# A change to a kernel

A Trainium2 kernel in raw Bass. Each change is traced through the code before it is run; then its result is given, and at the end why.

## The inputs

From the reference program:

~~~python
D_MODEL = 1024
BATCH = 1
SEQ = 512
DEPTH = 1
DEC_BATCH = 1
DEC_SEQ = 64
PAST_LEN = 1024
CHUNK = 64
N_META = 16
POOL_W = D_MODEL // 2
POOL_WINDOWS = (2, 4, 8, 16)
N_POOL_GROUPS = len(POOL_WINDOWS)
POOL_GC = POOL_W // N_POOL_GROUPS
POOL_STATE = max(POOL_WINDOWS) - 1
SB_HEADS = 8
SB_HEAD_DIM = 64
ATTN_W = SB_HEADS * SB_HEAD_DIM
QBLOCK = 128
D_FF = 4 * D_MODEL
IN_W = POOL_W + 3 * ATTN_W + 2 * D_MODEL
LN_EPS = 1e-5
ALPHA = (2.0 * DEPTH) ** 0.25
BETA_INIT = (8.0 * DEPTH) ** -0.25
SB_SCALE = SB_HEAD_DIM ** -0.5
kernel_name = "hybrid_pool_stickbreak_streaming_step"
_drawn_inputs = setup_inputs
def setup_inputs(seed: int = 0) -> dict:
    key = jax.random.key(seed)
    ks = jax.random.split(key, 24)
    def nrm(k, shape, scale):
        return jax.random.normal(k, shape, jnp.float32) * scale
    return {
        "x_prompt": nrm(ks[0], (BATCH, SEQ, D_MODEL), 1.0),
        "x_sample": nrm(ks[1], (DEC_BATCH, DEC_SEQ, D_MODEL), 1.0),
        "cache_k": nrm(ks[2], (DEPTH, DEC_BATCH, PAST_LEN, SB_HEADS, SB_HEAD_DIM), 1.0),
        "cache_v": nrm(ks[3], (DEPTH, DEC_BATCH, PAST_LEN, SB_HEADS, SB_HEAD_DIM), 1.0),
        "state_pool": nrm(ks[4], (DEPTH, DEC_BATCH, POOL_STATE, POOL_W), 1.0),
        "meta": nrm(ks[5], (N_META, D_MODEL), 1.0),
        "ln_in_g": 1.0 + nrm(ks[6], (D_MODEL,), 0.05),
        "ln_in_b": nrm(ks[7], (D_MODEL,), 0.02),
        "w_in": nrm(ks[8], (DEPTH, D_MODEL, IN_W), D_MODEL ** -0.5),
        "b_in": nrm(ks[9], (DEPTH, IN_W), 0.02),
        "w_pool_grp": nrm(ks[10], (DEPTH, N_POOL_GROUPS, POOL_GC, POOL_GC), POOL_GC ** -0.5),
        "pool_scale": 1.0 + nrm(ks[11], (DEPTH, POOL_W), 0.1),
        "w_br_pool": nrm(ks[12], (DEPTH, POOL_W, D_MODEL), POOL_W ** -0.5 * BETA_INIT),
        "w_br_attn": nrm(ks[13], (DEPTH, ATTN_W, D_MODEL), ATTN_W ** -0.5 * BETA_INIT),
        "w_out": nrm(ks[14], (DEPTH, D_MODEL, D_MODEL), D_MODEL ** -0.5 * BETA_INIT),
        "b_out": nrm(ks[15], (DEPTH, D_MODEL), 0.02),
        "ln1_g": 1.0 + nrm(ks[16], (DEPTH, D_MODEL), 0.05),
        "ln1_b": nrm(ks[17], (DEPTH, D_MODEL), 0.02),
        "w_mlp1": nrm(ks[18], (DEPTH, D_MODEL, D_FF), D_MODEL ** -0.5 * BETA_INIT),
        "b_mlp1": nrm(ks[19], (DEPTH, D_FF), 0.02),
        "w_mlp2": nrm(ks[20], (DEPTH, D_FF, D_MODEL), D_FF ** -0.5 * BETA_INIT),
        "b_mlp2": nrm(ks[21], (DEPTH, D_MODEL), 0.02),
        "ln2_g": 1.0 + nrm(ks[22], (DEPTH, D_MODEL), 0.05),
        "ln2_b": nrm(ks[23], (DEPTH, D_MODEL), 0.02),
    }
def setup_inputs(seed=0):
    import zlib
    import numpy as np
    out = dict(_drawn_inputs(seed))
    spreads = {}
    factors = {'cache_k': 8.0,
     'cache_v': 3.957,
     'state_pool': 4.142,
     'ln_in_b': 2.737,
     'pool_scale': 3.919,
     'b_out': 3.435,
     'ln1_b': 2.84,
     'b_mlp1': 6.828,
     'b_mlp2': 3.356,
     'ln2_b': 2.912}
    for name, (base, spread) in spreads.items():
        noise = np.random.default_rng([zlib.crc32(name.encode()), seed]).standard_normal(out[name].shape)
        drawn = base * np.exp(spread * noise) if base else spread * noise
        out[name] = __import__('jax').numpy.asarray(drawn.astype(out[name].dtype))
    for name, factor in factors.items():
        out[name] = (out[name] * factor).astype(out[name].dtype)
    return out
~~~

## The kernel

This version passes the check below. Parts that the changes do not touch are left out, as marked.

~~~python
from contextlib import ExitStack
import concourse.bass as bass
from concourse import mybir
F32 = mybir.dt.float32
F32R = mybir.dt.float32r
BF16 = mybir.dt.bfloat16
ALU = mybir.AluOpType
ACT = mybir.ActivationFunctionType
P = 128
D_MODEL, META, SEQ, DEC, PAST = 1024, 16, 512, 64, 1024
HEADS, HD = 8, 64
ATTN_W, POOL_W, D_FF = HEADS * HD, 512, 4096
POOL_WINDOWS = (2, 4, 8, 16)
STATE = max(POOL_WINDOWS) - 1
T = META + SEQ + DEC
TA = SEQ + DEC
HT, HA = T // 2, TA // 2
KC = D_MODEL // P
PAIRS = HEADS // 2
ALPHA = 2.0 ** 0.25
SB_SCALE = HD ** -0.5
LN_EPS = 1e-5
NEG = -1.0e30
BANK = 512
EXP_AND_LN, SIGMOIDS = 6, 2
UNIT = KC * P
U_K, U_Q, U_V, U_U, U_GATE, U_BR, U_OUT = 0, 4, 8, 12, 16, 32, 40
U_MLP1, U_MLP2 = (48, 80), (64, 96)
UNITS = 112
RAW, SPLIT = 4, 2
N_K, N_Q, N_U, N_GATE, N_BR, N_OUT = 0, 4, 8, 12, 28, 36
N_MLP1, N_MLP2 = (44, 68), (60, 84)
FH = D_FF // P // 2
V_BIN, V_PSCALE, V_BOUT = 0, 32, 36
V_LNIN_G, V_LNIN_B, V_LN1_G, V_LN1_B, V_LN2_G, V_LN2_B = 44, 52, 60, 68, 76, 84
V_B1, V_B2, V_COUNT = 92, 124, 132
C_U, C_Q, C_K, C_GATE = 0, 4, 8, 16
# ... lines 38 to 59 left out
LAG = 4
SHIFT_AFTER = ((), (), (0,), (1, 2), (3, 4), (5,))
# ... lines 62 to 64 left out
    at = 0
# ... lines 66 to 69 left out
def encoder_step(nc, x, wstream, vecs_d, bv_d, kc_d, vc_d, state_d, wpool_d, y_out, k_out, v_out, s_out):
    with ExitStack() as ctx:
        base = 16512
        def sb(name, shape, dt, at):
            return nc.alloc_sbuf_tensor_at(name, [P] + shape, dt, offset=base + 4 * at)
        def sem(name):
            return ctx.enter_context(nc.semaphore(name))
        raw = sb("raw", [RAW, UNIT], F32, 0)
        whi = sb("whi", [SPLIT, UNIT], F32R, 4096)
        wlo = sb("wlo", [SPLIT, UNIT], F32R, 6144)
        h_hi = sb("h_hi", [KC, T], F32R, 8192)
        h_lo = sb("h_lo", [KC, T], F32R, 12928)
# ... lines 82 to 92 left out
        b1_now = sb("b1_now", [4], F32, 19224)
        wpool = sb("wpool", [4, P], F32, 19232)
        A0 = 19744
# ... lines 96 to 109 left out
        inv_d = sb("inv_d", [P], F32, A0 + 32832)
        pool_hi = sb("pool_hi", [4, TA], F32R, A0 + 9216)
        pool_lo = sb("pool_lo", [4, TA], F32R, A0 + 11520)
        mix_hi = sb("mix_hi", [KC, TA], F32R, A0 + 13824)
        mix_lo = sb("mix_lo", [KC, TA], F32R, A0 + 23360)
        br_a = sb("br_a", [2, HA], F32, A0 + 29000)
# ... lines 116 to 123 stand in the diff
        small = ctx.enter_context(nc.psum_tensor("small", [P, BANK], F32))
        zf = z[:, :, :].rearrange("p b n -> p (b n)")
        vecs_in, bv_in, wpool_in = sem("vecs_in"), sem("bv_in"), sem("wpool_in")
        kc_in, vc_in, state_in = sem("kc_in"), sem("vc_in"), sem("state_in")
        x_in = [[sem(f"x_in{h}_{k}") for k in range(KC // 2)] for h in range(2)]
        unit_in = [sem(f"unit_in{s}") for s in range(RAW)]
        hi_split, lo_split = sem("hi_split"), sem("lo_split")
        half_done, unit_done = sem("half_done"), sem("unit_done")
        bank_free = [sem("bank_free0"), sem("bank_free1")]
# ... lines 133 to 138 left out
        sphi_done, splo_done, run_done, tri_done, w_done, pv_done = (
            sem("sphi_done"), sem("splo_done"), sem("run_done"), sem("tri_done"), sem("w_done"), sem("pv_done"))
        attn_hi_done, attn_lo_done = sem("attn_hi_done"), sem("attn_lo_done")
        win_done, ust_done, pooled = sem("win_done"), sem("ust_done"), sem("pooled")
        pool_mm, pool_scaled, pool_hi_done, pool_lo_done = (
            sem("pool_mm"), sem("pool_scaled"), sem("pool_hi_done"), sem("pool_lo_done"))
# ... lines 145 to 151 stand in the diff
            def __init__(self, name, width, r_at, tmp_at, g, b, col, direct, by_dve, sq_slots=2):
                self.w, self.hw, self.g, self.b, self.col = width, width // 2, g, b, col
                self.direct, self.by_dve = direct, by_dve
                self.r = sb(name + "_r", [KC, width], F32, A0 + r_at)
                t = [sb(f"{name}_{s}", [n, width], F32, A0 + tmp_at + o * width)
# ... lines 157 to 165 left out
                self.s = {s: sem(f"{name}_{s}") for s in names}
                self.half_d = [sem(f"{name}_half_d{h}") for h in range(2)] if name == "ln_in" else None
                last = KC - direct
                self.terms = last if direct else KC // 2
                self.per = {"half_sq": last, "terms": self.terms, "msq": 1, "mean": 1, "var": 2, "guess": 3, "rstd": 2,
                            "scaled": KC, "hi": KC, "lo": KC, "centred_v": by_dve[0], "centred_g": KC - by_dve[0]}
# ... lines 172 to 179 stand in the diff
            def cols(self, h):
                return slice(h * self.hw, (h + 1) * self.hw)
            def shift_bank(self, h):
                return z[:, 2, 0:self.hw] if h == 0 else small[:, 0:self.hw]
            def mean_bank(self, h):
                return z[:, h, 0:self.hw]
            def sq_bank(self, h):
# ... lines 187 to 197 stand in the diff
        def _(sp):
            def load_unit(q4, j, first=False):
                if not first:
                    sp.wait_ge(lo_split, (q4 - 1) * RAW + j + 1)
                sp.dma_start(raw[:, j, :], wstream[q4 * RAW + j]).then_inc(unit_in[j], 16)
# ... lines 203 to 228 left out
        def _(pe):
            def split_ready(q4, j):
                pe.wait_ge(lo_split, 4 * q4 + j + 1)
            def product(out, j, k, hi, lo, first, last):
                w_h, w_l = whi[:, j % SPLIT, bass.ts(k, P)], wlo[:, j % SPLIT, bass.ts(k, P)]
# ... lines 234 to 236 left out
            def linear(q4, j, n, hi, lo, col, hw, chunk0=0, chunk_ready=None, part=(True, True)):
                split_ready(q4, j)
                opens, closes = part
                def free(h):
# ... lines 241 to 280 left out
            def norm_shift(ln, h):
                pe.matmul(ln.shift_bank(h), inv_d[:, :], ln.r[:, 0, ln.cols(h)], start=True, stop=True)\
                    .then_inc(ln.s["shift_mm"], 1)
# ... lines 284 to 483 left out
            pe.wait_ge(attn_lo_done, 2 + HEADS - 1)
            branch_attn(0, 0)
            branch_attn(0, 1)
            for m in range(1, 8):
# ... lines 488 to 508 stand in the diff
                def mlp2(it, units=4):
                    for j in range(units):
                        pe.wait_ge(f_lo_done, 2 * FH * s + FH * (j % 2 + 1))
                        linear(U_MLP2[s] // 4 + it, j, N_MLP2[s] + 2 * it + j // 2, f_hi, f_lo, 0, HA,
                               chunk0=KC * (j % 2), part=(j % 2 == 0, j % 2 == 1))
# ... lines 514 to 543 left out
        def _(act):
            def apart():
                act.wait_ge(consts, 1)
            def split(q4, j):
                act.wait_ge(unit_in[j], 16 * (q4 + 1))
# ... lines 549 to 554 stand in the diff
                act.add_instruction(mybir.InstLoadActFuncSet(
                    name=nc.get_next_instruction_name(), act_func_set_id=table_set, engine=act.engine))
            def square_chunk(ln, k, par):
                act.wait_ge(ln.s["d"], k + 1)
                if not isinstance(k, int):
                    act.wait_ge(ln.s["sumsq"], k - 1)
                elif k >= 2:
                    act.wait_ge(ln.s["sumsq"], max(k - 2, 1))
                nc.scalar.activation(ln.sq[:, par, :], ln.r[:, bass.ds(k, 1), :], ACT.Square)\
                    .then_inc(ln.s["sq"], 1)
            def square_half(ln, k, h):
                i = k - ln.direct
                act.wait_ge(*ln.d_ready(h, i))
                slot = k if ln is ln_in else k % 2
                if ln is not ln_in:
                    act.wait_ge(ln.s["sumsq"], k - 2)
                nc.scalar.activation(ln.sq[:, slot, ln.cols(h)], ln.r[:, k, ln.cols(h)], ACT.Square)\
                    .then_inc(ln.s["half_sq"], 1)
            def mean_out(ln, h):
                act.wait_ge(*ln.count("terms", h, ln.terms))
                nc.scalar.activation(ln.var[:, 0, ln.cols(h)], ln.mean_bank(h), ACT.Square)\
                    .then_inc(ln.s["msq"], 1)
                nc.scalar.activation(ln.mean[:, 0, ln.cols(h)], ln.mean_bank(h), ACT.Copy)\
                    .then_inc(ln.s["mean"], 1)
            def root(ln, h):
                c = ln.cols(h)
                rstd = ln.rstd[:, 0, c]
                act.wait_ge(*ln.count("var", h, 2))
                nc.scalar.activation(rstd, ln.var[:, 0, c], ACT.Ln).then_inc(ln.s["guess"], 1)
                act.wait_ge(*ln.count("guess", h, 1))
                nc.scalar.activation(rstd, rstd, ACT.Exp, scale=-0.5).then_inc(ln.s["guess"], 1)
                act.wait_ge(*ln.count("guess", h, 2))
                nc.scalar.activation(ln.sumsq[:, 0, c], rstd, ACT.Square).then_inc(ln.s["guess"], 1)
            def norm_hi(ln, k, h):
                act.wait_ge(*ln.count("scaled", h, k + 1))
                c = ln.cols(h)
                out = ln.r[:, k, c] if ln is ln2 else h_hi[:, k, ln.col + c.start:ln.col + c.stop]
                nc.scalar.activation(out, ln.r[:, k, c], ACT.Identity, bias=vec(ln.b + k))\
                    .then_inc(ln.s["hi"], 1)
# ... lines 594 to 695 left out
            def after_half(u, h):
                if h:
                    split((u + 2) // 4, (u + 2) % 4)
                elif u < U_GATE:
                    m = u - U_U
                    act.wait_ge(half_done, N_U + m + 1)
                    nc.scalar.activation(u_t[:, m, 0:HT], lin[:, 0, 0:HT], ACT.Identity,
                                         bias=vec(V_BIN + C_U + m)).then_inc(bank_free[0], 1)
                else:
                    m = u - U_GATE
                    act.wait_ge(half_done, N_GATE + m + 1)
                    nc.scalar.activation(gates[:, m // KC, m % KC, 0:HA], lin[:, 0, 0:HA], ACT.Identity,
                                         bias=vec(V_BIN + C_GATE + m)).then_inc(bank_free[0], 1)
# ... lines 709 to 724 left out
                    after_half(u, h)
                head_out_hi(i)
            act.wait_ge(v_stored, 32)
            use_tables(SIGMOIDS)
# ... lines 729 to 734 stand in the diff
                    split_next(U_BR // 4 + m // 4, m % 4)
                for h in range(2):
                    act.wait_ge(br_summed, 2 * m + h + 1)
                    nc.scalar.activation(mix_hi[:, m, h * HA:(h + 1) * HA], br_a[:, h, :], ACT.Copy)\
# ... lines 739 to 803 stand in the diff
                        if h == 0:
                            act.wait_ge(f_lo_done, 2 * (FH * s + c))
                            act.wait_ge(half_done, N_MLP1[s] + c + 1)
                        else:
                            act.wait_ge(unit_done, U_MLP1[s] + c + 1)
                        nc.scalar.activation(relu_t[:, h, :], lin[:, h, 0:HA], ACT.Relu,
                                             bias=b1_now[:, j:j + 1]).then_inc(bank_free[h], 1)
                        act.wait_ge(bank_free[h], N_MLP1[s] + c + 1)
                        apart()
# ... lines 813 to 820 stand in the diff
                    with act.Fori(0, 4) as it:
                        for j in range(4):
                            m = 2 * it + j // 2
                            split_next(U_MLP2[0] // 4 + it, j)
                            if j % 2:
                                act.wait_ge(half_done, N_MLP2[0] + m + 1)
# ... lines 827 to 862 left out
        def _(dve):
            tt = nc.vector.tensor_tensor
            stt = nc.vector.scalar_tensor_tensor
            def split(q4, j):
                dve.wait_ge(hi_split, 4 * q4 + j + 1)
                tt(wlo[:, j % SPLIT, :], raw[:, j, :], whi[:, j % SPLIT, :].bitcast(F32), ALU.subtract)\
# ... lines 869 to 874 stand in the diff
                                        ALU.mult).then_inc(ln.s["shift"], 1)
            def shifted(ln, k):
                tt(ln.r[:, bass.ds(k, 1), :], ln.r[:, bass.ds(k, 1), :], ln.shift[:, 0:1, :], ALU.subtract)\
                    .then_inc(ln.s["d"], 1)
# ... lines 879 to 881 left out
            def variance(ln, h):
                c = ln.cols(h)
                dve.wait_ge(*ln.count("msq", h, 1))
                nc.vector.scalar_tensor_tensor(out=ln.var[:, 0, c], in0=ln.sq_bank(h), scalar=LN_EPS,
                                               in1=ln.var[:, 0, c], op0=ALU.add, op1=ALU.subtract)\
                    .then_inc(ln.s["var"], 1)
                dve.wait_ge(*ln.count("var", h, 1))
                nc.vector.tensor_scalar(ln.var[:, 0, c], ln.var[:, 0, c], LN_EPS, None, ALU.max)\
                    .then_inc(ln.s["var"], 1)
            def centre(ln, h):
                c = ln.cols(h)
                if ln.by_dve[h]:
                    dve.wait_ge(*ln.count("mean", h, 1))
                for k in range(ln.by_dve[h]):
                    tt(ln.r[:, k, c], ln.r[:, k, c], ln.mean[:, 0, c], ALU.subtract)\
                        .then_inc(ln.s["centred_v"], 1)
            def inverse(ln, h):
                c = ln.cols(h)
                dve.wait_ge(*ln.count("guess", h, 3))
                stt(out=ln.sumsq[:, 0, c], in0=ln.var[:, 0, c], scalar=-0.5, in1=ln.sumsq[:, 0, c],
                    op0=ALU.mult, op1=ALU.mult).then_inc(ln.s["rstd"], 1)
                dve.wait_ge(*ln.count("rstd", h, 1))
                stt(out=ln.rstd[:, 0, c], in0=ln.sumsq[:, 0, c], scalar=1.5, in1=ln.rstd[:, 0, c],
                    op0=ALU.add, op1=ALU.mult).then_inc(ln.s["rstd"], 1)
                dve.wait_ge(*ln.count("rstd", h, 2))
# ... lines 907 to 914 left out
            def norm_lo(ln, k, h):
                c = ln.cols(h)
                cc = slice(ln.col + c.start, ln.col + c.stop)
# ... lines 918 to 920 left out
            def scale_half(ln, h, between=None):
                for k in range(KC):
                    norm_scale(ln, k, h)
                    if ln is not ln2 and k:
                        norm_lo(ln, k - 1, h)
                    if between is not None:
                        between(k)
                if ln is not ln2:
                    norm_lo(ln, KC - 1, h)
# ... lines 930 to 1071 left out
            for i in range(ITEMS):
# ... lines 1073 to 1085 left out
                if i == ITEMS - 1:
                    pool_lo_part(0, slice(0, SEQ), u_t[:, :, META:UP])
                    pool_lo_part(1, slice(SEQ, TA), u_t[:, :, UP + STATE:UT])
                for u, h in AFTER[i]:
                    after_half(u, h)
                head_out_lo(i)
                if ITEMS - 5 <= i <= ITEMS - 3:
# ... lines 1093 to 1098 stand in the diff
                    dve.wait_ge(half_done, N_BR + m + 1) if h == 0 else dve.wait_ge(unit_done, U_BR + m + 1)
                    dve.wait_ge(sig_done, 2 * m + 2)
                    if m:
                        dve.wait_ge(mix_lo_done, 2 * m + h - 1)
                    tt(br_a[:, h, :], lin[:, h, 0:HA], gates[:, 0, m, cols], ALU.mult)
                    tt(br_b[:, h, :], xo[:, h, 0:HA], gates[:, 1, m, cols], ALU.mult).then_inc(bank_free[h], 1)
                    dve.wait_ge(bank_free[h], N_BR + m + 1)
                    tt(br_a[:, h, :], br_a[:, h, :], br_b[:, h, :], ALU.add).then_inc(br_summed, 1)
                    if h == 0 and m:
                        split_next(U_BR // 4 + m // 4, m % 4)
# ... lines 1109 to 1185 stand in the diff
                        dve.wait_ge(bank_free[h], N_MLP1[s] + c + 1)
                        tt(relu_sq[:, h, :], relu_t[:, h, :], relu_t[:, h, :], ALU.mult).then_inc(f_sq_done, 1)
                        dve.wait_ge(f_sq_done, 2 * (FH * s + c) + h + 1)
                        dve.wait_ge(f_hi_done, 2 * (FH * s + c) + h + 1)
                        cols = slice(h * HA, (h + 1) * HA)
# ... lines 1191 to 1198 stand in the diff
                    with dve.Fori(0, 4) as it:
                        for j in range(4):
                            m = 2 * it + j // 2
                            split_next(U_MLP2[0] // 4 + it, j)
# ... lines 1203 to 1212 left out
                else:
                    dve.wait_ge(ln2_added, 2 * KC)
                    U4 = U_MLP2[1] // 4
                    def add_half(it, m, h):
# ... lines 1217 to 1220 left out
                        cols = slice(h * HA, (h + 1) * HA)
# ... lines 1222 to 1231 left out
                    nc.vector.tensor_copy(ln2.var[:, 0, 0:1], ln2.r[:, 0, TA - 1:TA]).then_inc(ln2.s["res"], 1)
# ... lines 1233 to 1269 left out
        def _(pool):
            nc.gpsimd.memset(inv_d[:, :], 1.0 / D_MODEL).then_inc(made, 1)
            def centre(ln, h, first=0, stop=KC):
                pool.wait_ge(*ln.count("mean", h, 1))
                c = ln.cols(h)
                for k in range(max(first, ln.by_dve[h]), stop):
                    nc.gpsimd.tensor_tensor(ln.r[:, k, c], ln.r[:, k, c], ln.mean[:, 0, c], ALU.subtract)\
                        .then_inc(ln.s["centred_g"], 1)
            def lo_part(u):
                pool.wait_ge(hi_split, u + 1)
                nc.gpsimd.tensor_tensor(wlo[:, u % SPLIT, :], raw[:, u % RAW, :],
                                        whi[:, u % SPLIT, :].bitcast(F32), ALU.subtract).then_inc(lo_split, 1)
# ... lines 1282 to 1334 left out
            done = 2
# ... lines 1336 to 1358 left out
            def add_chunk(ln, k, par):
                pool.wait_ge(ln.s["d"], k + 1)
                first = isinstance(k, int) and k == 1
                if not first:
                    pool.wait_ge(ln.s["sum"], k - 1)
                nc.gpsimd.tensor_tensor(ln.sum[:, 0:1, :], ln.r[:, 0:1, :] if first else ln.sum[:, 0:1, :],
                                        ln.r[:, bass.ds(k, 1), :], ALU.add).then_inc(ln.s["sum"], 1)
                pool.wait_ge(ln.s["sq"], k + 1)
                if not first:
# ... lines 1368 to 1381 stand in the diff
            centre(ln2, 1)
def kernel(**inputs):
    import numpy as np
    import concourse.bacc as bacc
# ... lines 1386 to 1399 left out
    cols = [a["b_in"][0], a["pool_scale"][0], a["b_out"][0], a["ln_in_g"], a["ln_in_b"], a["ln1_g"][0],
# ... lines 1401 to 1424 left out
~~~

## The check

Each version is built for the chip and then run in the instruction-level simulator with its race detector on. The run must end, and the outputs must be finite and agree with the reference within bounds. A version can fail by a data race, a semaphore race, a deadlock, NaN or inf, wrong values, a read of memory that it has not written, or a refusal by the build. The simulator fills memory that was never written with NaN and refuses most reads of bytes that still belong to an earlier tile.

## Change 1, to the kernel above

~~~diff
--- before.py
+++ after.py
@@ -116,8 +116,17 @@
         br_b = sb("br_b", [2, HA], F32, A0 + 29576)
         f_hi = sb("f_hi", [FH, TA], F32R, A0 + 4608)
         f_lo = sb("f_lo", [FH, TA], F32R, A0 + 13824)
-        relu_t = sb("relu_t", [2, HA], F32, A0 + 29000)
-        relu_sq = sb("relu_sq", [2, HA], F32, A0 + 29576)
+        relu_t = sb("relu_t", [2, HA], F32, 17664)
+        relu_sq = sb("relu_sq", [2, HA], F32, 18240)
+        stay_hi = [sb(f"stay_hi{i}", [2, UNIT], F32R, A0 + at) for i, at in enumerate((4608, 9216, 18432))]
+        stay_lo = [sb(f"stay_lo{i}", [2, UNIT], F32R, A0 + at + 2 * UNIT) for i, at in enumerate((4608, 9216, 18432))]
+        r1 = sb("r1", [KC, TA], F32, A0)
+        sum1, sumsq1, var1, rstd1, mean1 = (
+            sb(name, [TA], F32, A0 + 27968 + i * TA)
+            for i, name in enumerate(("sum1", "sumsq1", "var1", "rstd1", "mean1")))
+        sq1 = sb("sq1", [2, TA], F32, A0 + 27968 + 5 * TA)
+        first_r = sb("first_r", [TA], F32R, A0 + 27968 + 7 * TA)
+        ones_r = sb("ones_r", [P], F32R, A0 + 32576)
         z = ctx.enter_context(nc.psum_tensor("z", [P, 3, BANK], F32))
         xo = ctx.enter_context(nc.psum_tensor("xo", [P, 2, BANK], F32))
         lin = ctx.enter_context(nc.psum_tensor("lin", [P, 2, BANK], F32))
@@ -145,7 +154,14 @@
         sig_done, br_summed, mix_hi_done, mix_lo_done = (
             sem("sig_done"), sem("br_summed"), sem("mix_hi_done"), sem("mix_lo_done"))
         shift1_done, pair_added, pair_sq_added = sem("shift1_done"), sem("pair_added"), sem("pair_sq_added")
-        hi_added, prepared = sem("hi_added"), sem("prepared")
+        n1_prep1, n1_prep, n1_first, n1_shift, n1_d0 = (
+            sem("n1_prep1"), sem("n1_prep"), sem("n1_first"), sem("n1_shift"), sem("n1_d0"))
+        n1_sq, n1_sum, n1_sumsq, n1_terms = sem("n1_sq"), sem("n1_sum"), sem("n1_sumsq"), sem("n1_terms")
+        n1_msq, n1_mean, n1_var, n1_guess, n1_rstd = (
+            sem("n1_msq"), sem("n1_mean"), sem("n1_var"), sem("n1_guess"), sem("n1_rstd"))
+        n1_centred_v, n1_centred_g, n1_scaled, n1_hi, n1_lo = (
+            sem("n1_centred_v"), sem("n1_centred_g"), sem("n1_scaled"), sem("n1_hi"), sem("n1_lo"))
+        ones_made = sem("ones_made")
         b1_loaded, ln2_added = sem("b1_loaded"), sem("ln2_added")
         f_hi_done, f_sq_done, f_lo_done = sem("f_hi_done"), sem("f_sq_done"), sem("f_lo_done")
         class Norm:
@@ -172,8 +188,6 @@
             def count(self, name, h, n):
                 return self.s[name], h * self.per[name] + n
             def d_ready(self, h, i):
-                if self is ln1:
-                    return bank_free[i], N_OUT + 6 + h + 1
                 if self is ln2:
                     return bank_free[h], N_MLP2[1] + 8
                 return self.half_d[h], i + 1
@@ -187,11 +201,31 @@
                 return xo[:, h, 0:self.hw]
         ln_in = Norm("ln_in", T, 18752, 23488, V_LNIN_G, V_LNIN_B, 0, 0, (3, 0), KC)
         pair_sum = (ln_in.sum, ln_in.sumsq, sb("pair_sum2", [1, T], F32, A0 + 23488 + 14 * T))
-        ln1 = Norm("ln1", TA, 0, 4608, V_LN1_G, V_LN1_B, META, 6, (0, 0))
         ln2 = Norm("ln2", TA, 0, 23040, V_LN2_G, V_LN2_B, META, 7, (0, 0))
         block = ctx.enter_context(nc.Block())
         def vec(col):
             return vecs[:, bass.ds(col, 1)]
+        BY_DVE1 = 4
+        def half(h):
+            return slice(h * HA, (h + 1) * HA)
+        def out_home(m):
+            if m < 2:
+                return whi[:, m, :], wlo[:, m, :]
+            return stay_hi[m // 2 - 1][:, m % 2, :], stay_lo[m // 2 - 1][:, m % 2, :]
+        def mlp1_home(j):
+            if j < 2:
+                return whi[:, j, :], wlo[:, j, :]
+            return stay_hi[1][:, j - 2, :], stay_lo[1][:, j - 2, :]
+        def r1_ready(m, h):
+            if m == 0:
+                return n1_d0, h + 1
+            return bank_free[m % 2], N_OUT + 4 * h + m // 2 + 1
+        def r1_mean(h):
+            return z[:, h, 0:HA]
+        def r1_sq(h):
+            return xo[:, h, 0:HA]
+        def r1_shift(h):
+            return z[:, 2, 0:HA] if h == 0 else small[:, 0:HA]
         def v_bank(t):
             return xo[:, t, :] if t < 2 else lin[:, t - 2, :] if t < 4 else small[:, :]
         @block.sync
@@ -488,21 +522,73 @@
                 for h in range(2):
                     branch_pool(m, h)
                     branch_attn(m, h)
-            for m in range(6):
-                linear(U_OUT // 4 + m // 4, m % 4, N_OUT + m, mix_hi, mix_lo, 0, HA,
-                       chunk_ready=(lambda k, h: pe.wait_ge(mix_lo_done, 2 * k + h + 1)) if m == 0 else None)
-                if m == 1:
-                    pe.wait_ge(ln1.s["res"], 1)
-                    norm_shift(ln1, 0)
-                    norm_shift(ln1, 1)
-            linear_pair(U_OUT + 6, N_OUT + 6, mix_hi, mix_lo, 0, HA, between=lambda: norm_sums(ln1, 0))
-            norm_sums(ln1, 1)
+            def kept(out, home, k, hi, lo, first, last):
+                w_h, w_l = home[0][:, bass.ts(k, P)], home[1][:, bass.ts(k, P)]
+                pe.matmul(out, w_h, hi, start=first, stop=False)
+                pe.matmul(out, w_h, lo, start=False, stop=False)
+                return pe.matmul(out, w_l, hi, start=False, stop=last)
+            def r1_sums(h):
+                pe.wait_ge(n1_sum, 7 * (h + 1))
+                pe.matmul(r1_mean(h), inv_d[:, :], sum1[:, half(h)], start=True, stop=True)
+                pe.wait_ge(n1_sumsq, 7 * (h + 1))
+                pe.matmul(r1_sq(h), inv_d[:, :], sumsq1[:, half(h)], start=True, stop=True).then_inc(n1_terms, 1)
+            def out_pass(h):
+                c = half(h)
+                for m in range(KC):
+                    bank = lin[:, m % 2, 0:HA]
+                    if h == 0:
+                        pe.wait_ge(lo_split, U_OUT + m + 1)
+                    pe.wait_ge(bank_free[m % 2], N_OUT + 4 * h + m // 2)
+                    for k in range(KC):
+                        if m == 0:
+                            pe.wait_ge(mix_lo_done, 2 * k + h + 1)
+                        last = kept(bank, out_home(m), k, mix_hi[:, k, c], mix_lo[:, k, c], k == 0,
+                                    m == 0 and k == KC - 1)
+                    if m:
+                        if m == 1:
+                            pe.wait_ge(ones_made, 1)
+                            pe.wait_ge(n1_first, h + 1)
+                        last = pe.matmul(bank, ones_r[:, :], first_r[:, c], start=False, stop=True)
+                    last.then_inc(unit_done if h else half_done, 1)
+                    if m == 1:
+                        pe.matmul(r1_shift(h), ones_r[:, :], first_r[:, c], start=True, stop=True)\
+                            .then_inc(n1_shift, 1)
+                    if h == 1 and m == 0:
+                        r1_sums(0)
+            out_pass(0)
+            out_pass(1)
+            def mlp1_kept(j, h, k):
+                c = slice(META + h * HA, META + (h + 1) * HA)
+                return kept(lin[:, j % 2, 0:HA], mlp1_home(j), k, h_hi[:, k, c], h_lo[:, k, c], k == 0, k == KC - 1)
+            for j in range(4):
+                pe.wait_ge(lo_split, U_MLP1[0] + j + 1)
+                pe.wait_ge(bank_free[j % 2], N_MLP1[0] + j // 2)
+                for k in range(KC):
+                    if j == 0:
+                        pe.wait_ge(n1_lo, k + 1)
+                    last = mlp1_kept(j, 0, k)
+                last.then_inc(half_done, 1)
+                if j == 0:
+                    r1_sums(1)
+            for k in range(KC + LAG):
+                if k < KC:
+                    if k == 0:
+                        pe.wait_ge(bank_free[0], N_MLP1[0] + 2)
+                    pe.wait_ge(n1_lo, KC + k + 1)
+                    last = mlp1_kept(0, 1, k)
+                    if k == KC - 1:
+                        last.then_inc(unit_done, 1)
+                if k >= LAG:
+                    if k == LAG:
+                        pe.wait_ge(bank_free[1], N_MLP1[0] + 2)
+                    last = mlp1_kept(1, 1, k - LAG)
+            last.then_inc(unit_done, 1)
+            for j in range(2, 4):
+                pe.wait_ge(bank_free[j % 2], N_MLP1[0] + 3)
+                for k in range(KC):
+                    last = mlp1_kept(j, 1, k)
+                last.then_inc(unit_done, 1)
             for s in range(2):
-                if s == 0:
-                    linear_pair(U_MLP1[0], N_MLP1[0], h_hi, h_lo, META, HA,
-                                chunk_ready=lambda k, h: pe.wait_ge(*ln1.count("lo", h, k + 1)))
-                    for j in range(2, 4):
-                        linear(U_MLP1[0] // 4, j, N_MLP1[0] + j, h_hi, h_lo, META, HA)
                 with pe.Fori(1 - s, FH // 4) as it:
                     for j in range(4):
                         linear(U_MLP1[s] // 4 + it, j, N_MLP1[s] + 4 * it + j, h_hi, h_lo, META, HA)
@@ -549,6 +635,10 @@
                 if not (isinstance(q4, int) and 4 * q4 + j < SPLIT):
                     act.wait_ge(unit_done, 4 * q4 + j - 1)
                 nc.scalar.activation(whi[:, j % SPLIT, :], raw[:, j, :], ACT.Copy).then_inc(hi_split, 1)
+            def split_kept(u, home, free):
+                act.wait_ge(unit_in[u % RAW], 16 * (u // RAW + 1))
+                act.wait_ge(unit_done, free)
+                nc.scalar.activation(home[0], raw[:, u % RAW, :], ACT.Copy).then_inc(hi_split, 1)
             def split_next(q4, j):
                 split(q4 + (j + 1) // 4, (j + 1) % 4)
             def use_tables(table_set):
@@ -729,6 +819,11 @@
             def gate(m):
                 for g in range(2):
                     nc.scalar.activation(gates[:, g, m, :], gates[:, g, m, :], ACT.Sigmoid).then_inc(sig_done, 1)
+            def residual_hi(m):
+                act.wait_ge(bank_free[0], N_BR + m + 1)
+                act.wait_ge(bank_free[1], N_BR + m + 1)
+                nc.scalar.activation(r1[:, m, :], h_hi[:, m, META:T].bitcast(F32), ACT.Identity,
+                                     bias=vec(V_BOUT + m), scale=ALPHA).then_inc(n1_prep1, 1)
             gate(0)
             for m in range(8):
                 if m:
@@ -739,65 +834,109 @@
                         .then_inc(mix_hi_done, 1)
                     if h == 0 and m < 7:
                         gate(m + 1)
+                if m:
+                    residual_hi(m - 1)
             use_tables(EXP_AND_LN)
-            def out_half(m, h, bank):
-                nc.scalar.activation(ln1.r[:, m, ln1.cols(h)], lin[:, bank, 0:HA], ACT.Identity,
-                                     bias=vec(V_BOUT + m)).then_inc(bank_free[bank], 1)
-            for m in range(6):
-                split_next(U_OUT // 4 + m // 4, m % 4)
-                act.wait_ge(half_done, N_OUT + m + 1)
-                out_half(m, 0, 0)
-                for k in SHIFT_AFTER[m - 1] if m else ():
-                    square_chunk(ln1, k, k % 2)
-                act.wait_ge(unit_done, U_OUT + m + 1)
-                out_half(m, 1, 1)
-            split(U_OUT // 4 + 1, 3)
-            square_chunk(ln1, 5, 1)
-            square_half(ln1, 6, 0)
-            square_half(ln1, 7, 0)
-            mean_out(ln1, 0)
-            root(ln1, 0)
-            split(U_MLP1[0] // 4, 0)
-            square_half(ln1, 6, 1)
-            for k in range(KC):
-                norm_hi(ln1, k, 0)
-                if k == 1:
-                    square_half(ln1, 7, 1)
-                    split(U_MLP1[0] // 4, 1)
-                if k == 4:
-                    mean_out(ln1, 1)
-                if k == 5:
-                    root(ln1, 1)
+            def split_out(m):
+                if m >= 2:
+                    act.wait_ge(bank_free[0], N_OUT)
+                    act.wait_ge(bank_free[1], N_OUT)
+                split_kept(U_OUT + m, out_home(m), U_OUT - 1 + min(m, 1))
+            def first_chunk(h):
+                act.wait_ge(bank_free[0], N_OUT + 4 * h + 1)
+                nc.scalar.activation(first_r[:, half(h)], r1[:, 0, half(h)], ACT.Copy, scale=-1.0)\
+                    .then_inc(n1_first, 1)
+            def square1(m, h):
+                act.wait_ge(*r1_ready(m, h))
+                if m >= 2:
+                    act.wait_ge(n1_sumsq, 7 * h + max(m - 2, 1))
+                nc.scalar.activation(sq1[:, m % 2, half(h)], r1[:, m, half(h)], ACT.Square).then_inc(n1_sq, 1)
+            def mean1_out(h):
+                act.wait_ge(n1_terms, h + 1)
+                nc.scalar.activation(var1[:, half(h)], r1_mean(h), ACT.Square).then_inc(n1_msq, 1)
+                nc.scalar.activation(mean1[:, half(h)], r1_mean(h), ACT.Copy).then_inc(n1_mean, 1)
+            def root1(h):
+                c = half(h)
+                act.wait_ge(n1_var, 2 * h + 2)
+                nc.scalar.activation(rstd1[:, c], var1[:, c], ACT.Ln).then_inc(n1_guess, 1)
+                act.wait_ge(n1_guess, 3 * h + 1)
+                nc.scalar.activation(rstd1[:, c], rstd1[:, c], ACT.Exp, scale=-0.5).then_inc(n1_guess, 1)
+                act.wait_ge(n1_guess, 3 * h + 2)
+                nc.scalar.activation(sumsq1[:, c], rstd1[:, c], ACT.Square).then_inc(n1_guess, 1)
+            def norm1_hi(k, h):
+                act.wait_ge(n1_scaled, KC * h + k + 1)
+                nc.scalar.activation(h_hi[:, k, META + h * HA:META + (h + 1) * HA], r1[:, k, half(h)], ACT.Identity,
+                                     bias=vec(V_LN1_B + k)).then_inc(n1_hi, 1)
+            def split_mlp1(j):
+                split_kept(U_MLP1[0] + j, mlp1_home(j), U_OUT + (1, 2, 5, 6)[j])
+            residual_hi(7)
+            split_out(1)
+            split_out(2)
+            first_chunk(0)
+            for m in range(1, 8):
+                if m + 2 < KC:
+                    split_out(m + 2)
+                square1(m - 1, 0)
+            square1(7, 0)
+            split_mlp1(0)
+            first_chunk(1)
+            mean1_out(0)
+            root1(0)
+            split_mlp1(1)
+            norm1_hi(0, 0)
+            square1(0, 1)
+            norm1_hi(1, 0)
+            norm1_hi(2, 0)
+            square1(1, 1)
+            norm1_hi(3, 0)
+            norm1_hi(4, 0)
+            square1(2, 1)
+            norm1_hi(5, 0)
+            norm1_hi(6, 0)
+            square1(3, 1)
+            norm1_hi(7, 0)
+            split_mlp1(2)
+            square1(4, 1)
+            split_mlp1(3)
+            square1(5, 1)
+            square1(6, 1)
+            square1(7, 1)
             def load_b1(col):
                 nc.scalar.activation(b1_now[:, :], vecs[:, bass.ds(col, 4)], ACT.Copy).then_inc(b1_loaded, 1)
-            def hidden_tile(e, h):
+            def hidden_tile(j, h):
+                i, e = 4 * h + j, j % 2
                 if h:
-                    act.wait_ge(f_lo_done, e + 1)
-                    act.wait_ge(unit_done, U_MLP1[0] + e + 1)
+                    act.wait_ge(unit_done, U_MLP1[0] + j + 1)
                 else:
-                    act.wait_ge(half_done, N_MLP1[0] + e + 1)
+                    act.wait_ge(half_done, N_MLP1[0] + j + 1)
+                if i >= 2:
+                    act.wait_ge(f_lo_done, i - 1)
                 nc.scalar.activation(relu_t[:, e, :], lin[:, e, 0:HA], ACT.Relu,
-                                     bias=b1_now[:, e:e + 1]).then_inc(bank_free[e], 1)
-                act.wait_ge(bank_free[e], N_MLP1[0] + h + 1)
-                nc.scalar.activation(f_hi[:, e, h * HA:(h + 1) * HA], relu_t[:, e, :],
-                                     ACT.Square).then_inc(f_hi_done, 1)
+                                     bias=b1_now[:, j:j + 1]).then_inc(bank_free[e], 1)
+                act.wait_ge(bank_free[e], N_MLP1[0] + i // 2 + 1)
+                nc.scalar.activation(f_hi[:, j, half(h)], relu_t[:, e, :], ACT.Square).then_inc(f_hi_done, 1)
             load_b1(V_B1)
             act.wait_ge(b1_loaded, 1)
-            for k in range(KC):
-                norm_hi(ln1, k, 1)
-                if k == 1:
-                    hidden_tile(0, 0)
-                if k == 4:
-                    hidden_tile(1, 0)
-            split(U_MLP1[0] // 4, 2)
+            hidden_tile(0, 0)
+            mean1_out(1)
+            root1(1)
+            hidden_tile(1, 0)
+            for k in range(3):
+                norm1_hi(k, 1)
+            hidden_tile(2, 0)
+            for k in range(3, 6):
+                norm1_hi(k, 1)
+            hidden_tile(3, 0)
+            for k in range(6, 8):
+                norm1_hi(k, 1)
             hidden_tile(0, 1)
-            hidden_tile(1, 1)
+            split(U_MLP1[0] // 4 + 1, 0)
+            for j in range(1, 4):
+                hidden_tile(j, 1)
             def hidden(s, it):
-                first = isinstance(it, int)
-                if not first:
-                    load_b1(V_B1 + FH * s + 4 * it)
-                    act.wait_ge(b1_loaded, FH // 4 * s + it + 1)
-                for j in range(2 if first else 0, 4):
+                load_b1(V_B1 + FH * s + 4 * it)
+                act.wait_ge(b1_loaded, FH // 4 * s + it + 1)
+                for j in range(4):
                     c = 4 * it + j
                     split_next(U_MLP1[s] // 4 + it, j)
                     for h in range(2):
@@ -813,8 +952,6 @@
                         nc.scalar.activation(f_hi[:, bass.ds(c, 1), h * HA:(h + 1) * HA], relu_t[:, h:h + 1, :],
                                              ACT.Square).then_inc(f_hi_done, 1)
             for s in range(2):
-                if s == 0:
-                    hidden(0, 0)
                 with act.Fori(1 - s, FH // 4) as it:
                     hidden(s, it)
                 if s == 0:
@@ -869,6 +1006,9 @@
                     .then_inc(lo_split, 1)
             def split_next(q4, j):
                 split(q4 + (j + 1) // 4, (j + 1) % 4)
+            def split_kept(u, home):
+                dve.wait_ge(hi_split, u + 1)
+                tt(home[1], raw[:, u % RAW, :], home[0].bitcast(F32), ALU.subtract).then_inc(lo_split, 1)
             def norm_shift(ln, h):
                 dve.wait_ge(ln.s["shift_mm"], h + 1)
                 nc.vector.tensor_scalar(ln.shift[:, 0, ln.cols(h)], ln.shift_bank(h), D_MODEL / P, None,
@@ -1093,6 +1233,10 @@
                     pool_scale(i - (ITEMS - 5))
                 if i == ITEMS - 2:
                     pool_scale(4)
+            def residual_lo(m):
+                dve.wait_ge(n1_prep1, m + 1)
+                stt(out=r1[:, m, :], in0=h_lo[:, m, META:T].bitcast(F32), scalar=ALPHA, in1=r1[:, m, :],
+                    op0=ALU.mult, op1=ALU.add).then_inc(n1_prep, 1)
             for m in range(8):
                 for h in range(2):
                     cols = slice(h * HA, (h + 1) * HA)
@@ -1109,77 +1253,119 @@
                     dve.wait_ge(mix_hi_done, 2 * m + h + 1)
                     tt(mix_lo[:, m, cols], br_a[:, h, :], mix_hi[:, m, cols].bitcast(F32), ALU.subtract)\
                         .then_inc(mix_lo_done, 1)
-            def add_residual(m):
-                for part, done in ((h_hi, hi_added), (h_lo, ln1.s["res"])):
-                    stt(out=ln1.r[:, m, :], in0=part[:, m, META:T].bitcast(F32), scalar=ALPHA,
-                        in1=ln1.r[:, m, :], op0=ALU.mult, op1=ALU.add).then_inc(done, 1)
-                    dve.wait_ge(done, m + 1)
-            def prepare(m):
-                n = 2 * (m - 6)
-                h_cols = slice(META, T)
-                nc.vector.tensor_scalar(ln1.r[:, m, :], h_hi[:, m, h_cols].bitcast(F32), ALPHA, None, ALU.mult)\
-                    .then_inc(prepared, 1)
-                dve.wait_ge(prepared, n + 1)
-                stt(out=ln1.r[:, m, :], in0=h_lo[:, m, h_cols].bitcast(F32), scalar=ALPHA, in1=ln1.r[:, m, :],
-                    op0=ALU.mult, op1=ALU.add).then_inc(prepared, 1)
-            for m in range(6):
-                split_next(U_OUT // 4 + m // 4, m % 4)
-                dve.wait_ge(bank_free[0], N_OUT + m + 1)
-                dve.wait_ge(bank_free[1], N_OUT + m + 1)
-                if m == 5:
-                    split(U_OUT // 4 + 1, 3)
-                add_residual(m)
-                if m == 2:
-                    norm_shift(ln1, 0)
-                    norm_shift(ln1, 1)
-                    dve.wait_ge(ln1.s["shift"], 2)
-                for k in SHIFT_AFTER[m]:
-                    shifted(ln1, k)
-                if m < 2:
-                    prepare(6 + m)
-                if m in (3, 4):
-                    dve.wait_ge(prepared, 4)
-                    tt(ln1.r[:, m + 3, :], ln1.r[:, m + 3, :], ln1.shift[:, 0, :], ALU.subtract)\
-                        .then_inc(prepared, 1)
+                if m:
+                    residual_lo(m - 1)
             def out_half(m, h):
                 if h == 0:
                     dve.wait_ge(half_done, N_OUT + m + 1)
+                    dve.wait_ge(n1_prep, m + 1)
                 else:
                     dve.wait_ge(unit_done, U_OUT + m + 1)
-                c = ln1.cols(h)
-                stt(out=ln1.r[:, m, c], in0=lin[:, m - 6, 0:HA], scalar=vec(V_BOUT + m), in1=ln1.r[:, m, c],
-                    op0=ALU.add, op1=ALU.add).then_inc(bank_free[m - 6], 1)
-            dve.wait_ge(prepared, 6)
-            out_half(6, 0)
-            out_half(7, 0)
-            variance(ln1, 0)
-            inverse(ln1, 0)
-            out_half(6, 1)
-            def between_1(k):
-                if k == 1:
-                    out_half(7, 1)
-                if k == 5:
-                    variance(ln1, 1)
-                if k == 6:
-                    inverse(ln1, 1)
-            scale_half(ln1, 0, between_1)
-            scale_half(ln1, 1)
-            def hidden_tile(e, h):
-                i = 2 * h + e
-                dve.wait_ge(bank_free[e], N_MLP1[0] + h + 1)
+                tt(r1[:, m, half(h)], lin[:, m % 2, 0:HA], r1[:, m, half(h)], ALU.add).then_inc(bank_free[m % 2], 1)
+            def first_shifted(h):
+                dve.wait_ge(n1_shift, h + 1)
+                tt(r1[:, 0, half(h)], r1_shift(h), r1[:, 0, half(h)], ALU.add).then_inc(n1_d0, 1)
+            def variance1(h):
+                c = half(h)
+                dve.wait_ge(n1_msq, h + 1)
+                stt(out=var1[:, c], in0=r1_sq(h), scalar=LN_EPS, in1=var1[:, c], op0=ALU.add, op1=ALU.subtract)\
+                    .then_inc(n1_var, 1)
+                dve.wait_ge(n1_var, 2 * h + 1)
+                nc.vector.tensor_scalar(var1[:, c], var1[:, c], LN_EPS, None, ALU.max).then_inc(n1_var, 1)
+            def centre1(h):
+                for k in range(BY_DVE1):
+                    tt(r1[:, k, half(h)], r1[:, k, half(h)], r1_mean(h), ALU.subtract).then_inc(n1_centred_v, 1)
+            def inverse1(h):
+                c = half(h)
+                dve.wait_ge(n1_guess, 3 * h + 3)
+                stt(out=sumsq1[:, c], in0=var1[:, c], scalar=-0.5, in1=sumsq1[:, c], op0=ALU.mult, op1=ALU.mult)\
+                    .then_inc(n1_rstd, 1)
+                dve.wait_ge(n1_rstd, 2 * h + 1)
+                stt(out=r1_shift(h), in0=sumsq1[:, c], scalar=1.5, in1=rstd1[:, c], op0=ALU.add, op1=ALU.mult)\
+                    .then_inc(n1_rstd, 1)
+                dve.wait_ge(n1_rstd, 2 * h + 2)
+            def scale1(k, h):
+                if k < BY_DVE1:
+                    dve.wait_ge(n1_centred_v, BY_DVE1 * h + k + 1)
+                else:
+                    dve.wait_ge(n1_centred_g, (KC - BY_DVE1) * h + k - BY_DVE1 + 1)
+                stt(out=r1[:, k, half(h)], in0=r1[:, k, half(h)], scalar=vec(V_LN1_G + k), in1=r1_shift(h),
+                    op0=ALU.mult, op1=ALU.mult).then_inc(n1_scaled, 1)
+            def norm1_lo(k, h):
+                cc = slice(META + h * HA, META + (h + 1) * HA)
+                dve.wait_ge(n1_hi, KC * h + k + 1)
+                stt(out=h_lo[:, k, cc], in0=r1[:, k, half(h)], scalar=vec(V_LN1_B + k),
+                    in1=h_hi[:, k, cc].bitcast(F32), op0=ALU.add, op1=ALU.subtract).then_inc(n1_lo, 1)
+            def hidden_tile(j, h):
+                i, e = 4 * h + j, j % 2
+                dve.wait_ge(bank_free[e], N_MLP1[0] + i // 2 + 1)
                 tt(relu_sq[:, e, :], relu_t[:, e, :], relu_t[:, e, :], ALU.mult).then_inc(f_sq_done, 1)
                 dve.wait_ge(f_sq_done, i + 1)
                 dve.wait_ge(f_hi_done, i + 1)
-                tt(f_lo[:, e, h * HA:(h + 1) * HA], relu_sq[:, e, :],
-                   f_hi[:, e, h * HA:(h + 1) * HA].bitcast(F32), ALU.subtract).then_inc(f_lo_done, 1)
+                tt(f_lo[:, j, half(h)], relu_sq[:, e, :], f_hi[:, j, half(h)].bitcast(F32), ALU.subtract)\
+                    .then_inc(f_lo_done, 1)
+            def split_out(m):
+                split_kept(U_OUT + m, out_home(m))
+            def split_mlp1(j):
+                split_kept(U_MLP1[0] + j, mlp1_home(j))
+            residual_lo(7)
+            split_out(1)
+            split_out(2)
+            for m in range(KC):
+                out_half(m, 0)
+                if m == 1:
+                    first_shifted(0)
+                if m + 3 < KC:
+                    split_out(m + 3)
+            out_half(0, 1)
+            split_mlp1(0)
+            variance1(0)
+            centre1(0)
+            out_half(1, 1)
+            first_shifted(1)
+            inverse1(0)
+            scale1(0, 0)
+            scale1(1, 0)
+            norm1_lo(0, 0)
+            split_mlp1(1)
+            out_half(2, 1)
+            for k in (2, 3, 4):
+                scale1(k, 0)
+                norm1_lo(k - 1, 0)
+            out_half(3, 1)
+            for k in (5, 6, 7):
+                scale1(k, 0)
+                norm1_lo(k - 1, 0)
+            out_half(4, 1)
+            norm1_lo(7, 0)
+            split_mlp1(2)
+            out_half(5, 1)
+            split_mlp1(3)
+            out_half(6, 1)
+            out_half(7, 1)
             hidden_tile(0, 0)
+            variance1(1)
+            centre1(1)
+            inverse1(1)
+            scale1(0, 1)
             hidden_tile(1, 0)
-            split(U_MLP1[0] // 4, 2)
+            for k in (1, 2, 3):
+                scale1(k, 1)
+                norm1_lo(k - 1, 1)
+            hidden_tile(2, 0)
+            for k in (4, 5, 6):
+                scale1(k, 1)
+                norm1_lo(k - 1, 1)
+            hidden_tile(3, 0)
+            scale1(7, 1)
+            norm1_lo(6, 1)
+            norm1_lo(7, 1)
             hidden_tile(0, 1)
-            hidden_tile(1, 1)
+            split(U_MLP1[0] // 4 + 1, 0)
+            for j in range(1, 4):
+                hidden_tile(j, 1)
             def hidden(s, it):
-                first = isinstance(it, int)
-                for j in range(2 if first else 0, 4):
+                for j in range(4):
                     c = 4 * it + j
                     split_next(U_MLP1[s] // 4 + it, j)
                     for h in range(2):
@@ -1191,8 +1377,6 @@
                         tt(f_lo[:, bass.ds(c, 1), cols], relu_sq[:, h:h + 1, :],
                            f_hi[:, bass.ds(c, 1), cols].bitcast(F32), ALU.subtract).then_inc(f_lo_done, 1)
             for s in range(2):
-                if s == 0:
-                    hidden(0, 0)
                 with dve.Fori(1 - s, FH // 4) as it:
                     hidden(s, it)
                 if s == 0:
@@ -1368,14 +1552,33 @@
                     pool.wait_ge(ln.s["sumsq"], k - 1)
                 nc.gpsimd.tensor_tensor(ln.sumsq[:, 0, :], ln.sq[:, 0, :] if first else ln.sumsq[:, 0, :],
                                         ln.sq[:, par, :], ALU.add).then_inc(ln.s["sumsq"], 1)
-            for k in range(1, ln1.direct):
-                add_chunk(ln1, k, k % 2)
-            centre(ln1, 0, 0, 3)
-            lo_part(U_MLP1[0])
-            centre(ln1, 0, 3, 6)
-            lo_part(U_MLP1[0] + 1)
-            centre(ln1, 0, 6)
-            centre(ln1, 1)
+            pool.wait_ge(pooled, 1)
+            nc.gpsimd.memset(ones_r[:, :].bitcast(F32), 1.0 / P).then_inc(ones_made, 1)
+            def add1(m, h):
+                c = half(h)
+                pool.wait_ge(*r1_ready(m, h))
+                if m == 1:
+                    pool.wait_ge(*r1_ready(0, h))
+                else:
+                    pool.wait_ge(n1_sum, 7 * h + m - 1)
+                nc.gpsimd.tensor_tensor(sum1[:, c], r1[:, 0, c] if m == 1 else sum1[:, c], r1[:, m, c], ALU.add)\
+                    .then_inc(n1_sum, 1)
+                pool.wait_ge(n1_sq, KC * h + m + 1)
+                if m > 1:
+                    pool.wait_ge(n1_sumsq, 7 * h + m - 1)
+                nc.gpsimd.tensor_tensor(sumsq1[:, c], sq1[:, 0, c] if m == 1 else sumsq1[:, c], sq1[:, m % 2, c],
+                                        ALU.add).then_inc(n1_sumsq, 1)
+            def centre1(h):
+                pool.wait_ge(n1_mean, h + 1)
+                for k in range(BY_DVE1, KC):
+                    nc.gpsimd.tensor_tensor(r1[:, k, half(h)], r1[:, k, half(h)], mean1[:, half(h)], ALU.subtract)\
+                        .then_inc(n1_centred_g, 1)
+            for m in range(1, KC):
+                add1(m, 0)
+            centre1(0)
+            for m in range(1, KC):
+                add1(m, 1)
+            centre1(1)
             for k in range(1, ln2.direct):
                 add_chunk(ln2, k, k % 2)
             centre(ln2, 0)
~~~

### Trace

1. Hunks, in order.
- Buffers: `relu_t`/`relu_sq` move to words 17664/18240. New: `stay_*`, `r1`, `sum1`…`mean1`, `sq1`, `first_r`, `ones_r`.
- Semaphores: `hi_added`, `prepared` and `ln1` go; the `n1_*` set and `ones_made` arrive.
- Helpers: homes, `r1_ready`, banks z[0..1], xo, z[2], small.
- PE: `out_pass`, `r1_sums`, and kept MLP1 units 0-3.
- ACT: `split_kept`, residual, squares, roots, hidden tiles.
- DVE: the mirror of ACT, plus `centre1`, `scale1`.
- Pool: `ones_r` memset, `add1`, `centre1`; `lo_part` calls dropped.

2. Space, relative to A0. `r1` is 0-4608. stay0 is 4608-8704, stay1 9216-13312, stay2 18432-22528. `mix_hi` is 13824-18432, `mix_lo` 23360-27968. The statistics run 27968-30848, `sq1` to 32000, `first_r` to 32576, `ones_r` to 32704, before `inv_d` at 32832. The new live buffers do not overlap one another. stay1 overlays `pool_hi`/`pool_lo`, and the statistics overlay `br_a`/`br_b`; these need ordering. `h_lo` ends at 12928+4736 = 17664, so `relu_t` begins after it. What occupies 17664-18816 is in left-out lines, as are the old tenants of stay0, stay2 and `r1`.

3. Are the stay buffers written while branch operands are still read? `split_out(m>=2)` waits for both `bank_free` at `N_OUT` = 36, after the last branch evacuation, so PE has finished reading `pool_hi`. DVE has also read its gates by then. `split_out(1)` writes `whi[1]` under `unit_done >= 40`, covering unit 39, that slot's last user. Closed for the visible tenants.

4. `residual_hi(m)` writes `r1[m]` during the branch phase. It waits for both banks at `N_BR+m+1`, matching a layout where `r1[m]` overlays gate row m. The gates' address is left out, so the match is not proven.

5. Bank counts. `out_half(m,h)` increments `bank_free[m % 2]`: four per pass and bank, 36 to 40 to 44 = `N_MLP1`. PE at h=0, m=0 waits 36, at h=1, m=0 waits 40, at h=1, m=7 waits 43. `half_done` gains eight in pass 0 (to 44), `unit_done` eight in pass 1 (to 48). The kept MLP1 gives each 4 and each bank 4, ending at 48/52/48, which the Fori from it=1 expects. The interleaved pair (0,1) and (1,1) lies in different lin banks, so one group's start does not clear the other's bits.

6. Reuse of kept homes. MLP1 j=0 takes `whi[0]` at `unit_done` 41 (out unit 0 done twice), j=1 at 42, j=2 takes unit 4's home at 45, j=3 unit 5's at 46. `hi_split` and `lo_split` rise in one order on ACT and DVE: out 0…7, then MLP1 0…3, then 52. `split(U_MLP1[0] // 4 + 1, 0)` waits `unit_done >= 51`. That needs (2,1), whose bank wait 47 is met by `hidden_tile(0,1)`, issued before it on ACT. It does not block itself.

7. Does the first pass deadlock? DVE does `out_half(0,0)`; ACT `first_chunk(0)` waits bank0 37, then gives `n1_first` 1. PE finishes m=1 and the shift; DVE does `out_half(1,0)` and `first_shifted(0)`. `split_out(3)` is issued on ACT before `square1(0,0)`, so DVE's copy can run. DVE `split_out(4)` waits for ACT after `square1(0,0)`, whose `n1_d0` 1 is already given. Last trip: `square1(7,0)` needs bank1 at 40 and `n1_sumsq` 5. Both arrive.

8. Second pass. PE m=0, then `r1_sums(0)` waits sum 7 and sumsq 7, which come from h=0 squares already issued. ACT: `split_mlp1(0)`, `first_chunk(1)`, `mean1_out(0)`, `root1(0)`; DVE: `out_half(0,1)`, `split_mlp1(0)`, `variance1(0)`. PE m=1 needs `n1_first` 2, which precedes ACT's wait for terms. `norm1_hi(2,0)` needs `n1_scaled` 3, after DVE's `out_half(2,1)`, which needs only PE m=2 with bank0 at 41. In the middle, DVE `norm1_lo(5,0)` needs `norm1_hi(5,0)`, behind `square1(2,1)`; that needs Pool's `add1(1,1)`, already free after `centre1(0)`. At the end `norm1_lo(7,0)` follows ACT's `square1(3,1)`, fed by `out_half(3,1)`. No cycle appears.

9. Hidden tiles. `relu_t[e]` is rewritten at i>=2 under `f_lo_done >= i-1`, so tile i-2 is finished. ACT and DVE both interleave tiles 1, 2, 3 of half 0 with the norm of half 1, and PE's j=2 wait of 45 follows tile 0. `f_hi` overlays stay0 and stay1: chunks 0-3 cover 4608-6912, touched after PE's first MLP1 group, later than all out products. stay1 meets chunk 8 only at it=2, after the kept units. Closed by `half_done` in issue order: the Trainium skill (TensorE) says matmuls complete in program order.

10. Square buffers. `square1(2)` and `square1(3)` wait 7h+1, freeing both slots after `add1(1)`; m=4 waits 7h+2, after slot 0's next reader. Halves are disjoint. `first_r` is overwritten per half, and `first_shifted` waits for `n1_shift`, which follows ACT's read of `r1[0]`.

11. DVE `centre1` reads `r1_mean(h)` in PSUM with no wait on `n1_mean`, and ACT's Copy reads that bank just after the `n1_msq` increment. Both only read, so bytes cannot go stale, but the Trainium skill (PSUM) says even two reads by different engines on a bank collide. Before it, DVE runs a 288-column PSUM op and a dependent clamp, waiting on `n1_var` between: by the cost table about 425 ns for the first alone. The Copy is about 383 ns and starts at once. Overlap is improbable in time, though no semaphore excludes it.

12. Operands. `first_shifted`, `centre1` and `scale1` each take one PSUM input, and `inverse1` writes fp32 to PSUM. Pool touches only SBUF. `ones_r` is written through `bitcast(F32)` and multiplied as F32R; 1/128 is exact. Whether the builder demands an F32R producer is not printed. PE waits `ones_made`, and the memset waits `pooled`; the former tenant of those bytes is left out.

13. Values. For m>=1, `ones_r` against `first_r` subtracts the mean of the rounded chunk 0. Chunk 0 adds the same PSUM shift, so all chunks share it and LayerNorm removes it. `r1` = ALPHA·(hi+lo) + bias + product. Mean and variance come from all eight chunks.

14. Weighing: counts, order and values close. Open are the unordered PSUM read-read of step 11, the `ones_r` dtype, and unseen tenants. The riskiest new access is `residual_hi` writing `r1[m]` during the branch; its `bank_free` waits at `N_BR+m+1` close it if gates lie beneath. The version is expected to pass, with a PSUM bank conflict the leading alternative.

Verdict before the run: it passes the check (chance of passing: 66 in 100).

### Result

The version failed with a data race.

~~~text
PsumBankConflict: PSUM bank conflict (core 0): DVE READ(z) and the earlier Activation READ(z) both use PSUM bank 0, partitions 0-31, and nothing orders them: the earlier instruction is Activation instruction #315 and engine DVE is only synchronized with Activation instructions through #314.
Prior Instruction I-5424 : ACT Activation out=[dt.float32@mean1_103_set:[[576, 128], [1, 288]]] in=[dt.float32@z_set:[[1536, 128], [1, 288]], 0, 1, 0] func=ActivationFunctionType.Copy  update:S[n1_mean]++1
Current Instruction I-6890 : DVE TensorTensor out=[dt.float32@r1_98_set:[[4608, 128], [1, 288]]] in=[dt.float32@r1_98_set:[[4608, 128], [1, 288]], dt.float32@z_set:[[1536, 128], [1, 288]]] op=AluOpType.subtract  update:S[n1_centred_v]++1
~~~

## Trying a fix

Step 11 found this. READ(z) by DVE is `centre1(0)` on `r1_mean(0)`, PSUM bank 0; I-5424, Activation #315, is the Copy incrementing `n1_mean`. Synchronization through #314 covers only the preceding Square. DVE must wait for `n1_mean` `h + 1`.

~~~diff
--- before.py
+++ after.py
@@ -1274,4 +1274,5 @@
                 nc.vector.tensor_scalar(var1[:, c], var1[:, c], LN_EPS, None, ALU.max).then_inc(n1_var, 1)
             def centre1(h):
+                dve.wait_ge(n1_mean, h + 1)
                 for k in range(BY_DVE1):
                     tt(r1[:, k, half(h)], r1[:, k, half(h)], r1_mean(h), ALU.subtract).then_inc(n1_centred_v, 1)
~~~

The wait orders every DVE mean read after the ACT Copy, for both halves. ACT issues that Copy directly after the Square which `variance1` already requires, so no new cycle appears. Only ACT increments `n1_mean`, once per half, and no count or address changes. The remaining risk is a later fault hidden by this one: unseen buffer tenants, F32R operands or the second norm. The odds favour a pass. Chance of passing: 80 in 100.

The patched version passed the check.

The run confirms the missing wait: the patched version passes, though it was not run on a chip. The try's phrase "covers only the preceding Square" is too narrow, since synchronization through #314 takes in that Square and every earlier Activation instruction. The patch cures the fault for both halves, and DVE still subtracts the mean straight from PSUM.

## Why change 1 failed

The rule that decides the case comes from the message and from the Trainium skill (PSUM): two engines that access one bank and quadrant at the same time collide, ACT and DVE reads included, so a semaphore must keep them apart. Before the change, `ln1` had `by_dve` of `(0, 0)`, so DVE centred nothing there, and Pool subtracted the SBUF copy `ln.mean`. After it DVE subtracts `r1_mean(h)` from PSUM, and its latest wait on ACT is for `n1_msq`, the Square before the Copy. On a chip an overlap raises an error, and the colliding readers mostly get wrong data.

The trace in hindsight. Step 11 found the exact pair and the rule, then discounted them by timing: about 425 ns for one DVE operation against 383 ns for the Copy. The check asks for an ordering, not for a likely overlap, and step 11 itself wrote that "no semaphore excludes it". Step 14 then ranked that unordered pair below a pass. The old DVE `centre` printed in the file shows the missing kind of line: `dve.wait_ge(*ln.count("mean", h, 1))` before its subtracts, though it reads the SBUF copy.

Step 14 also said that order closes while listing this unordered pair as open, and it named `residual_hi` the riskiest new access, although the patched version leaves `residual_hi` unchanged and passes.

Steps 9 and 10 hold where they count: chunks 0-3 of `f_hi` are 4 × 576 = 2304 words, and `add1(2)` makes the second `n1_sumsq` increment of its half.

To carry over. When a change makes an engine read a PSUM bank directly instead of an SBUF copy, find what orders that read against every other engine's access to the same quadrants of the bank, reads included; estimated durations do not replace that order.
